# Transformer layer with stick-breaking attention, gated convolution and gated MLP

A Trainium2 kernel in Tile, and a series of changes to it. Each change is traced through the code, then its result is given.

The kernel computes one layer over 512 tokens and 16 meta tokens, with features on the partitions. Each large product splits weights and activations into an F32R high part and a remainder and issues three matmuls per k-tile and output part, while most weights of the input projections stream through the tags `raw`, `whi` and `wlo`. After each k-tile of a `product`, `tick()` lowers the counts in `waiting` and calls deferred work such as `x_scale`, the `finish` of `qk_norm` and `attend`, so the place of that work in the code lies amid the matmuls of a later product. Temporaries pass through small rings: tags `e` and `e2` of `tmp` have two slots, tag `r` has three, and `sh` and `sl` of `apool` have one each. The engines are ordered by the tracked reads and writes of tiles and by the release of slots; the output projection and a seven-product block scheme for the MLP follow.

## The inputs

The reference program's inputs, by name, type and shape:

~~~text
x: float32 [1, 512, 2048]
meta_tokens: float32 [16, 2048]
g_mix: float32 [1, 2048]
w_in: float32 [1, 2048, 6144]
g_q: float32 [1, 128]
g_k: float32 [1, 128]
conv_w: float32 [1, 3, 1024]
g_attn_out: float32 [1, 1024]
g_conv_out: float32 [1, 1024]
w_out: float32 [1, 2048, 2048]
g_ffn: float32 [1, 2048]
w_gate: float32 [1, 2048, 5632]
w_up: float32 [1, 2048, 5632]
w_down: float32 [1, 5632, 2048]
~~~

## The kernel

This version passes the check below.

~~~python
import math
from contextlib import ExitStack
import concourse.bass as bass
import concourse.tile as tile
from concourse import mybir
from concourse.masks import make_identity
from concourse._compat import with_exitstack
F32 = mybir.dt.float32
F32R = mybir.dt.float32r
AF = mybir.ActivationFunctionType
ALU = mybir.AluOpType
PSUM = bass.MemoryType.PSUM
P = 128
D = 2048
SEQ = 512
META = 16
L = META + SEQ
HEADS = 8
FF = 5632
KT = D // P
FT = FF // P
CHUNKS = (4, 6, 6, 6)
T2 = SEQ // 2
EPS = 1e-6
Q0 = [0, 112, 240, 368, 496]
@with_exitstack
def hybrid_layer(ctx: ExitStack, tc: tile.TileContext, xT, w_in, w_out, w_gu, w_down, vecs, out):
    nc = tc.nc
    ve, sc, gp, pe = nc.vector, nc.scalar, nc.gpsimd, nc.tensor
    def open_pool(name, bufs=1, **kw):
        return tc.alloc_tile_pool(name=name, bufs=bufs, reuse_waits="tile", **kw)
    keep = ctx.enter_context(tc.tile_pool(name="keep", bufs=1))
    npool = open_pool("npool", side="right")
    wpool = open_pool("wpool", side="right")
    const = open_pool("const", side="right")
    tmp = open_pool("tmp", side="right")
    pp = open_pool("pp", 2, space=PSUM)
    sm = open_pool("sm", 4, space=PSUM)
    n_tmp = [0]
    def t512(cols=SEQ, tag="t", bufs=6):
        n_tmp[0] += 1
        return tmp.tile([P, cols], F32, tag=tag, bufs=bufs, name=f"tmp{n_tmp[0]}")
    def small(name):
        return sm.tile([P, 512], F32, tag="sm", name=name)
    vec = keep.tile([P, 75], F32, name="vec")
    gp.dma_start(vec, vecs)
    sc.preload_act_table_set("natural_log_exp_and_others")
    g_mix, g_ffn = vec[:, 0:16], vec[:, 16:32]
    g_att, g_cnv = vec[:, 32:40], vec[:, 40:48]
    g_q, g_k = vec[:, 48:49], vec[:, 49:50]
    cw = vec[:, 50:74]
    ones = const.tile([P, P], F32, name="ones")
    ve.memset(ones, 1.0)
    one = const.tile([P, 1], F32, name="one")
    ve.memset(one, 1.0)
    warm = small("warm")
    for i in range(10):
        pe.matmul(warm[:, :P], ones, ones, start=True, stop=True)
    ident = const.tile([P, P], F32, name="ident")
    make_identity(nc, ident)
    later = const.tile([P, P], F32, name="later")
    gp.affine_select(
        out=later, in_=ones, pattern=[[-1, P]], compare_op=ALU.is_gt, fill=0.0, base=0,
        channel_multiplier=1,
    )
    carry = const.tile([P, P], F32R, name="carry")
    ve.tensor_copy(carry, later)
    ve.tensor_copy(carry[0:1, :], ones[0:1, :])
    ones_r = keep.tile([P, P], F32R, name="ones_r")
    ve.tensor_copy(ones_r, ones)
    later_r = const.tile([P, P], F32R, name="later_r")
    ve.tensor_copy(later_r, later)
    gq_s = const.tile([P, 1], F32, name="gq_s")
    ve.tensor_scalar(gq_s, g_q, 1.0 / math.sqrt(P), None, ALU.mult)
    stream = []
    OUT_TILES = [k + 8 * half for k in range(8) for half in (1, 0)]
    def plan_w(src, n):
        stream.append((src, n))
    FIRST = ((0, 2), (2, 4), (4, 8), (8, 12), (12, 16))
    for a, b in FIRST:
        for c in (8, 0):
            plan_w(w_in[c, a // 8][:, (a % 8) * P : (a % 8 + b - a) * P], b - a)
    for j in range(HEADS):
        for c in (8 + j, j, 16 + j)[0 if j else 2 :]:
            for b in range(2):
                plan_w(w_in[c, b], 8)
    for j in range(HEADS):
        for c in (32 + j, 40 + j, 24 + j):
            for b in range(2):
                plan_w(w_in[c, b], 8)
    for b in range(2):
        plan_w(w_out[OUT_TILES[0], b], 8)
    raws, ready, taken = [], [], [0]
    SUB, AHEAD = 4, 4
    subs = [(i, a, min(a + SUB, n)) for i, (_, n) in enumerate(stream) for a in range(0, n, SUB)]
    def load_raw(pool=wpool, cols=8 * P, **kw):
        i = len(raws)
        src, n = stream[i]
        raws.append(pool.tile([P, cols], F32, name=f"raw{i}", **kw))
        tc.keep_in_program_order(nc.sync.dma_start(raws[i][:, : n * P], src))
    def prepare():
        i, a, b = subs[len(ready)]
        with tc.high_priority():
            if i == len(raws):
                load_raw(tag="raw", bufs=2)
            raw, c = raws[i][:, a * P : b * P], (b - a) * P
            hi = wpool.tile([P, SUB * P], F32R, tag="whi", bufs=AHEAD + 1, name=f"whi{i}_{a}")
            lo = wpool.tile([P, SUB * P], F32R, tag="wlo", bufs=AHEAD + 1, name=f"wlo{i}_{a}")
            sc.copy(hi[:, :c], raw)
            ve.tensor_tensor(lo[:, :c], raw, hi[:, :c].bitcast(F32), ALU.subtract)
        ready.append((hi, lo, b - a))
    def next_w():
        i = taken[0]
        taken[0] += 1
        while len(ready) < min(len(subs), i + 1 + AHEAD):
            prepare()
        hi, lo, n = ready[i]
        return [(hi[:, k * P : (k + 1) * P], lo[:, k * P : (k + 1) * P]) for k in range(n)]
    waiting = []
    def after(k_tiles, work):
        waiting.append([k_tiles, work])
    def tick():
        for w in waiting:
            w[0] -= 1
        while any(w[0] <= 0 for w in waiting):
            w = next(w for w in waiting if w[0] <= 0)
            waiting.remove(w)
            w[1]()
    def product_steps(parts, acts, n):
        k, last = 0, n - 1
        while k <= last:
            for wh, wl in next_w():
                ah, al = acts[k]
                for ps, a, b in parts:
                    pe.matmul(ps, wh, ah[:, a:b], start=k == 0, stop=False)
                for ps, a, b in parts:
                    pe.matmul(ps, wh, al[:, a:b], start=False, stop=False)
                for ps, a, b in parts:
                    pe.matmul(ps, wl, ah[:, a:b], start=False, stop=k == last)
                k += 1
                tick()
            yield
    def product(parts, acts):
        for _ in product_steps(parts, acts, len(acts)):
            pass
    def split(hi, lo, src, eng=ve):
        sc.copy(hi, src)
        eng.tensor_tensor(lo, src, hi.bitcast(F32), ALU.subtract)
    def rsqrt(dst, v, n, y=None, t=None, eng=ve):
        y = t512(n, "r", 3) if y is None else y
        t = t512(n, "r", 3) if t is None else t
        sc.activation(y[:, :n], v, AF.Ln)
        sc.activation(y[:, :n], y[:, :n], AF.Exp, scale=-0.5)
        eng.tensor_tensor(t[:, :n], y[:, :n], y[:, :n], ALU.mult)
        eng.tensor_tensor(t[:, :n], t[:, :n], v, ALU.mult)
        eng.tensor_scalar(t[:, :n], t[:, :n], -0.5, 1.5, ALU.mult, ALU.add)
        eng.tensor_tensor(dst, y[:, :n], t[:, :n], ALU.mult)
    def square_sum(acc, src, first, s=None):
        if first:
            sc.activation(acc, src, AF.Square)
        else:
            s = t512(src.shape[-1], "r", 3)[:, : src.shape[-1]] if s is None else s
            sc.activation(s, src, AF.Square)
            gp.tensor_tensor(acc, acc, s, ALU.add)
    oapool = open_pool("oapool")
    rpool = open_pool("rpool", side="right")
    xpool = open_pool("xpool", KT, side="right")
    raw_first = open_pool("raw_first", side="right")
    H = L // 2
    n_hl = []
    accs = [rpool.tile([P, L], F32, name=f"acc_x{i}") for i in range(2)]
    acc = accs[0]
    ms, r, eps_r2, r2 = accs[1], rpool.tile([P, L], F32, name="r"), accs[1], acc
    def x_scale():
        ve.tensor_tensor(acc, acc, accs[1], ALU.add)
        for a in (0, H):
            ps = small(f"ssx{a}")
            pe.matmul(ps[:, :H], ones, acc[:, a : a + H], start=True, stop=True)
            ve.tensor_scalar(ms[:, a : a + H], ps[:, :H], 1.0 / D, EPS, ALU.mult, ALU.add)
        rsqrt(r, ms, L)
        gp.tensor_scalar(eps_r2, ms, EPS, 0.0, ALU.mult, ALU.add)
        gp.tensor_tensor(r2, r, r, ALU.mult)
    xts = []
    def load_x(k):
        xts.append(xpool.tile([P, L], F32, tag="xt", name=f"xt{k}"))
        nc.sync.dma_start(xts[k], xT[k])
    def split_x(k):
        nh = npool.tile([P, L], F32R, tag=f"nh{k}", name=f"nh{k}")
        nl = npool.tile([P, L], F32R, tag=f"nl{k}", name=f"nl{k}")
        g = g_mix[:, k : k + 1]
        sc.activation(nh, xts[k], AF.Copy, scale=g)
        ve.scalar_tensor_tensor(nl, xts[k], g, nh.bitcast(F32), ALU.mult, ALU.subtract)
        n_hl.append((nh, nl))
    def square_x(k):
        if k < 2:
            sc.activation(accs[k], xts[k], AF.Square)
        else:
            s = t512(L, "r", 3)
            sc.activation(s, xts[k], AF.Square)
            ve.tensor_tensor(accs[k % 2], accs[k % 2], s, ALU.add)
    def halves(ps, n):
        return ps[:, :, :n]
    def two(t):
        return t.rearrange("p (a b) -> p a b", a=2)
    def read_qk(ps, g, cols):
        raw = t512(L, "e", 2)[:, :cols]
        s = t512(L, "e2", 2)[:, :cols]
        raw_v, s_v = (raw, s) if cols == SEQ else (two(raw), two(s))
        sc.activation(s_v, ps, AF.Square)
        sc.activation(raw_v, ps, AF.Copy, scale=g)
        return raw, s, cols
    pk0 = pp.tile([P, 2, 512], F32, tag="pp", name="pk0")
    pq0 = pp.tile([P, 2, 512], F32, tag="pp", name="pq0")
    steps = [
        product_steps([(pk0[:, 0, :H], 0, H), (pk0[:, 1, :H], H, L)], n_hl, KT),
        product_steps([(pq0[:, 0, :], META, L)], n_hl, KT),
    ]
    for a, b in FIRST:
        for i in range(2):
            load_raw(raw_first, (b - a) * P)
            if a == i == 0:
                load_x(0)
        for k in range(max(a, 1), b):
            load_x(k)
    for a, b in FIRST:
        for k in range(a, b):
            split_x(k)
        for step in steps:
            next(step)
    read_k0, read_q0 = read_qk(halves(pk0, H), g_k, L), read_qk(pq0[:, 0, :], gq_s, SEQ)
    for k in range(KT):
        square_x(k)
    after(14, x_scale)
    raw_first.release()
    xpool.release()
    apool = open_pool("apool", side="right")
    kns = [apool.tile([P, 640], F32, name=f"kn{i}") for i in range(1)]
    for t in kns:
        gp.memset(t[:, L:640], 0.0)
    oapool.tile([P, 48], F32, name="pad_oa")
    acc_c = oapool.tile([P, SEQ], F32, name="acc_c")
    acc_a = oapool.tile([P, SEQ], F32, name="acc_a")
    def o_slots(pool, name):
        t = pool.tile([P, 2 * HEADS * SEQ], F32R, name=name)
        return t.rearrange("p (h a t) -> p h a t", h=HEADS, a=2)
    oa_all = o_slots(oapool, "oa")
    oa = []
    def qk_norm(read, dst, parts_of, name):
        raw, s, cols = read
        sh = apool.tile([P, L], F32R, tag="sh", name=f"sh_{name}")[:, :cols]
        sl = apool.tile([P, L], F32R, tag="sl", name=f"sl_{name}")[:, :cols]
        cuts = [(0, cols)] if cols == SEQ else [(0, H), (H, L)]
        split(sh, sl, s)
        def finish():
            v = t512(L, "v", 2)[:, :cols]
            for a, b in cuts:
                q = small(f"ss_{name}{a}")[:, : b - a]
                pe.matmul(q, ones_r, sh[:, a:b], start=True, stop=False)
                pe.matmul(q, ones_r, sl[:, a:b], start=False, stop=True)
                ve.scalar_tensor_tensor(
                    v[:, a:b], q, 1.0 / P, eps_r2[:, L - cols + a : L - cols + b], ALU.mult, ALU.add
                )
            y = t512(L, "e2", 2)[:, :cols]
            rsqrt(y, v, cols)
            ve.tensor_tensor(dst, raw, y, ALU.mult)
            hi, lo, n = parts_of
            split(hi, lo, dst[:, :n])
        return finish
    SEG = [(0, 512), (512, 912), (912, 1344)]
    def head(h):
        if h:
            pk = pp.tile([P, 2, 512], F32, tag="pp", name=f"pk{h}")
            product([(pk[:, 0, :H], 0, H), (pk[:, 1, :H], H, L)], n_hl)
        read = read_qk(halves(pk, H), g_k, L) if h else read_k0
        kn = kns[0]
        kh = apool.tile([P, 384], F32R, tag="kh", name=f"kh{h}")
        kl = apool.tile([P, 384], F32R, tag="kl", name=f"kl{h}")
        after(8 if h else 17, qk_norm(read, kn[:, :L], (kh, kl, 384), f"k{h}"))
        if h:
            pq = pp.tile([P, 2, 512], F32, tag="pp", name=f"pq{h}")
            product([(pq[:, 0, :], META, L)], n_hl)
        read = read_qk(pq[:, 0, :], gq_s, SEQ) if h else read_q0
        qn = apool.tile([P, SEQ], F32, tag="qn", name=f"qn{h}")
        qh = apool.tile([P, SEQ], F32R, tag="qh", name=f"qh{h}")
        ql = apool.tile([P, SEQ], F32R, tag="ql", name=f"ql{h}")
        after(9 if h else 21, qk_norm(read, qn, (qh, ql, SEQ), f"q{h}"))
        pv = pp.tile([P, 2, 512], F32, tag="pp", name=f"pv{h}")
        product([(pv[:, 0, :H], 0, H), (pv[:, 1, :H], H, L)], n_hl)
        vt = t512(L, "e", 2)
        ve.tensor_tensor(two(vt[:, :L]), halves(pv, H), two(r), ALU.mult)
        after(6 if h else 15, lambda: attend(h, kn, kh, kl, qn, qh, ql, vt))
    def attend(h, kn, kh, kl, qn, qh, ql, vt):
        ta, tb = small(f"va{h}"), small(f"vb{h}")
        for b in range(4):
            pe.transpose(ta[:, b * P : (b + 1) * P], vt[:, b * P : (b + 1) * P], ident)
        pe.transpose(tb[:16, :P], vt[:, 512:L], ident)
        vh = apool.tile([P, 384], F32R, tag="vh", name=f"vh{h}")
        vl = apool.tile([P, 384], F32R, tag="vl", name=f"vl{h}")
        v32 = apool.tile([P, 256], F32, tag="v32", name=f"v32{h}")
        split(vh, vl, ta[:, :384])
        ve.tensor_copy(v32[:, :P], ta[:, 384:512])
        ve.tensor_copy(v32[:16, P:], tb[:16, :P])
        zs = []
        for b in range(3):
            z = small(f"z{h}_{b}")
            kk, q0 = slice(b * P, (b + 1) * P), Q0[b]
            n = SEQ - q0
            pe.matmul(z[:, :n], kh[:, kk], qh[:, q0:], start=True, stop=False)
            pe.matmul(z[:, :n], kh[:, kk], ql[:, q0:], start=False, stop=False)
            pe.matmul(z[:, :n], kl[:, kk], qh[:, q0:], start=False, stop=True)
            zs.append(z)
        z = zs[2]
        pe.matmul(z[:, 272:416], kn[:, 384:512], qn[:, 368:], start=True, stop=True)
        pe.matmul(z[:, 416:432], kn[:, 512:640], qn[:, 496:], start=True, stop=True)
        lw = apool.tile([P, 1344], F32, tag="lw", name=f"lw{h}")
        sp = apool.tile([P, 1344], F32, tag="sp", name=f"sp{h}")
        lb = apool.tile([P, 1344], F32, tag="lb", name=f"lb{h}")
        def causal(t, s):
            regions = {0: [(0, 112, 16)], 1: [(0, P, 0)], 2: [(0, P, 0), (272, 400, 0), (416, 432, 0)]}
            for a, b, base in regions[s]:
                v = t[:, SEG[s][0] + a : SEG[s][0] + b]
                gp.affine_select(
                    out=v, in_=v, pattern=[[1, b - a]], compare_op=ALU.is_gt, fill=0.0,
                    base=base, channel_multiplier=-1,
                )
        hl, ws = [None] * 3, [None] * 3
        for s in (2, 1, 0):
            a, b = SEG[s]
            z = zs[s][:, : b - a]
            sc.activation(lw[:, a:b], z, AF.Abs)
            sc.activation(lw[:, a:b], lw[:, a:b], AF.Exp, scale=-1.0)
            sc.activation(lw[:, a:b], lw[:, a:b], AF.Ln, bias=one[:, 0:1])
            ve.scalar_tensor_tensor(sp[:, a:b], z, 0.0, lw[:, a:b], ALU.max, ALU.add)
            ve.scalar_tensor_tensor(lb[:, a:b], z, 0.0, lw[:, a:b], ALU.min, ALU.subtract)
            causal(sp, s)
            th = apool.tile([P, b - a], F32R, tag=f"th{s}", name=f"sph{h}_{s}")
            tl = apool.tile([P, b - a], F32R, tag=f"tl{s}", name=f"spl{h}_{s}")
            split(th, tl, sp[:, a:b])
            hl[s] = (th, tl)
            if s == 2:
                late = lw[:, a : a + 288]
                ve.tensor_copy(late[:, :P], sp[:, 1184:1312])
                ve.tensor_tensor(late[:, P:144], sp[:, 1312:1328], sp[:, 1328:1344], ALU.add)
                gp.memset(late[:, 144:272], 0.0)
                ve.tensor_copy(late[:, 272:], sp[:, 1328:1344])
                bh = apool.tile([P, 288], F32R, tag="bh", name=f"bh{h}")
                bl = apool.tile([P, 288], F32R, tag="bl", name=f"bl{h}")
                split(bh, bl, late)
            else:
                gp.memset(lw[0:1, a : a + Q0[s + 1] - Q0[s]], 0.0)
        def sums(s):
            a, b = SEG[s]
            th, tl = hl[s]
            c = small(f"c{h}_{s}")
            if s == 2:
                pe.matmul(c[:, :432], later_r, th, start=True, stop=False)
                pe.matmul(c[:, :432], later_r, tl, start=False, stop=False)
                pe.matmul(c[:, P:416], ones_r, bh, start=False, stop=False)
                pe.matmul(c[:, P:416], ones_r, bl, start=False, stop=True)
            else:
                pe.matmul(c[:, : b - a], carry, th, start=True, stop=False)
                pe.matmul(c[:, : b - a], carry, tl, start=False, stop=True)
            if s:
                n, (a0, b0) = SEQ - Q0[s], SEG[s - 1]
                th, tl = hl[s - 1]
                ve.tensor_tensor(lw[0:1, b0 - n : b0], c[0:1, :n], sp[0:1, a : a + n], ALU.add)
                split(th[0:1, :], tl[0:1, :], lw[0:1, a0:b0])
                after(6, lambda: sums(s - 1))
            ve.tensor_tensor(lb[:, a:b], lb[:, a:b], c[:, : b - a], ALU.subtract)
            sc.activation(lw[:, a:b], lb[:, a:b], AF.Exp)
            causal(lw, s)
            n = (512, 400, 272)[s]
            th = apool.tile([P, b - a], F32R, tag=f"th{s}", name=f"wh{h}_{s}")
            tl = apool.tile([P, b - a], F32R, tag=f"tl{s}", name=f"wl{h}_{s}")
            split(th[:, :n], tl[:, :n], lw[:, a : a + n])
            ws[s] = (th[:, :n], tl[:, :n])
            if s == 0:
                after(11, lambda: mix(ws))
        def mix(ws):
            o = small(f"o{h}")
            for b in range(3):
                kk, q0 = slice(b * P, (b + 1) * P), Q0[b]
                th, tl = ws[b]
                pe.matmul(o[:, q0:], vh[:, kk], th, start=b == 0, stop=False)
                pe.matmul(o[:, q0:], vh[:, kk], tl, start=False, stop=False)
                pe.matmul(o[:, q0:], vl[:, kk], th, start=False, stop=False)
            pe.matmul(o[:, Q0[3] :], v32[:, :P], lw[:, 1184:1328], start=False, stop=False)
            pe.matmul(o[:, Q0[4] :], v32[:16, P:], lw[:16, 1328:1344], start=False, stop=True)
            g = g_att[:, h : h + 1]
            oh, ol = oa_all[:, h, 0], oa_all[:, h, 1]
            sc.activation(oh, o, AF.Copy, scale=g)
            ve.scalar_tensor_tensor(ol, o, g, oh.bitcast(F32), ALU.mult, ALU.subtract)
            square_sum(acc_a, o, h == 0)
            oa.append((oh, ol))
        after(14, lambda: sums(2))
    for h in range(HEADS):
        head(h)
    def token_scale(acc, dst, count, name, work, eng=ve):
        sh, sl, v, y, t = work
        split(sh, sl, acc, eng)
        ps = small(f"ss_{name}")
        pe.matmul(ps, ones_r, sh, start=True, stop=False)
        pe.matmul(ps, ones_r, sl, start=False, stop=True)
        ve.tensor_scalar(v, ps, 1.0 / count, EPS, ALU.mult, ALU.add)
        rsqrt(dst, v, SEQ, y, t, eng)
    def scale_a():
        sh, sl = (tmp.tile([P, SEQ], F32R, tag=t, bufs=2, name=f"{t}_a") for t in ("e", "e2"))
        token_scale(acc_a, acc_a, 1024, "a", (sh, sl, t512(SEQ, "v", 2)[:, :SEQ], None, None))
    C0, CH = 12, (L - 12) // 2
    oc = []
    for j in range(HEADS):
        pc = pp.tile([P, 2, 512], F32, tag="pp", name=f"pc{j}")
        product([(pc[:, 0, :CH], C0, C0 + CH), (pc[:, 1, :CH], C0 + CH, L)], n_hl)
        cu = t512(2 * CH, "e", 2)[:, : 2 * CH]
        ve.tensor_tensor(two(cu), halves(pc, CH), two(r2[:, C0:]), ALU.mult)
        pu = pp.tile([P, 2, 512], F32, tag="pp", name=f"pu{j}")
        product([(pu[:, 0, :CH], C0, C0 + CH), (pu[:, 1, :CH], C0 + CH, L)], n_hl)
        ve.tensor_tensor(two(cu), halves(pu, CH), two(cu), ALU.mult)
        y = t512(SEQ, "e2", 2)[:, :SEQ]
        sc.activation(y, cu[:, 2 : 2 + SEQ], AF.Copy, scale=cw[:, 3 * j : 3 * j + 1])
        for t in (1, 2):
            ve.scalar_tensor_tensor(
                y, cu[:, 2 + t : 2 + t + SEQ], cw[:, 3 * j + t : 3 * j + t + 1], y, ALU.mult, ALU.add
            )
        pb = pp.tile([P, 2, 512], F32, tag="pp", name=f"pb{j}")
        product([(pb[:, 0, :], META, L)], n_hl)
        gb = t512(SEQ, "v", 2)[:, :SEQ]
        ve.tensor_tensor(gb, pb[:, 0, :], r[:, META:], ALU.mult)
        gp.tensor_tensor(y, y, gb, ALU.mult)
        g = g_cnv[:, j : j + 1]
        if j == 0:
            assert not waiting
            after(10, scale_a)
            apool.release()
            ocpool = open_pool("ocpool")
            oc_all = o_slots(ocpool, "oc")
        oh, ol = oc_all[:, j, 0], oc_all[:, j, 1]
        sc.activation(oh, y, AF.Copy, scale=g)
        ve.scalar_tensor_tensor(ol, y, g, oh.bitcast(F32), ALU.mult, ALU.subtract)
        square_sum(acc_c, y, j == 0)
        oc.append((oh, ol))
    ps_out = [pp.tile([P, 2, 512], F32, tag="pp", name="po0")]
    product([(ps_out[0][:, 0, :], 0, SEQ)], oa)
    product([(ps_out[0][:, 1, :], 0, SEQ)], oc)
    assert not waiting and len(ready) == taken[0] == len(subs)
    rpool.release()
    tmp.release()
    const.release()
    wpool.release()
    npool.release()
    hpool = open_pool("hpool", side="right")
    sw = open_pool("sw", side="right")
    acc_h = hpool.tile([P, SEQ], F32, name="acc_h")
    hpool.tile([P, 24], F32, name="pad_h")
    pairs = []
    def gate_up(f):
        return 8, [w_gu[n, f, k] for k in range(2) for n in range(2)]
    def two_down(j, n):
        return 2 * n, [
            w_down[4 * j + m : 4 * j + m + 3 : 2, k, :, : n * P].rearrange("t p c -> p t c") for k in range(2) for m in range(2)
        ]
    for f in range(FT):
        pairs.append(gate_up(f))
    k0 = CHUNKS[0]
    for j in range(KT // 4):
        pairs.append(two_down(j, k0))
    for n in CHUNKS[1:]:
        for j in range(KT // 2):
            pairs.append((n, [w_down[2 * j + m, k][:, k0 * P : (k0 + n) * P] for k in range(2) for m in range(2)]))
        k0 += n
    quads, sums, split_w, used = {}, {}, [], [0]
    S_AHEAD = 2
    ORDER = ("21", "11", "12", "22")
    WIDE = 2 * KT - 2
    def load_quad(i, q):
        if i < len(pairs):
            n, srcs = pairs[i]
            quads[i, q] = sw.tile([P, 8 * P], F32, tag=f"b{q}", name=f"b{q}_{i}")[:, : n * P]
            src, dst = srcs[("11", "12", "21", "22").index(q)], quads[i, q]
            if len(src.shape) == 3:
                dst = dst.rearrange("p (t c) -> p t c", t=2)
            nc.sync.dma_start(dst, src)
    wide = []
    def load_wide():
        i = len(wide)
        q = ORDER[(i + 2) % 4]
        if i < WIDE:
            wide.append(sw.tile([P, 8 * P], F32, tag=f"b{q}", name=f"wide{i}"))
            nc.sync.dma_start(wide[i], w_out[OUT_TILES[1 + i // 2], i % 2])
        else:
            wide.append(None)
            load_quad(0, q)
    def split_quad(src, n):
        t = sw.tile([P, 2, 8 * P], F32R, tag="s", bufs=S_AHEAD + 1, name=f"s{len(split_w)}")
        hi, lo = (t[:, i, : n * P] for i in range(2))
        sc.copy(hi, src)
        ve.tensor_tensor(lo, src, hi.bitcast(F32), ALU.subtract)
        split_w.append((hi, lo))
    def add_quads(i, name, a, b):
        n = pairs[i][0]
        sums[name] = sw.tile([P, 8 * P], F32, tag="sum", bufs=2, name=f"{name}_{i}")[:, : n * P]
        ve.tensor_tensor(sums[name], a, b, ALU.add)
    def add_t3(i, b):
        add_quads(i, "t3", b["12"], b["22"])
        load_quad(i + 1, "12")
    def add_last(i, b):
        ve.tensor_tensor(sums["t2"], sums["t2"], b["21"], ALU.add)
        load_quad(i + 1, "21")
    FIRST_ORDER = (5, 0, 1, 2, 3, 4, 6)
    def prepare_pair():
        if len(split_w) < WIDE:
            with tc.high_priority():
                split_quad(wide[len(split_w)], 8)
                load_wide()
            return
        i, s = divmod(len(split_w) - WIDE, 7)
        if i == len(pairs):
            return
        n = pairs[i][0]
        if i == 0:
            s = FIRST_ORDER[s]
        with tc.high_priority():
            b = {q: quads[i, q] for q in ("11", "12", "21", "22") if (i, q) in quads}
            if s == 0:
                split_quad(b["11"], n)
                add_quads(i, "t1", b["11"], b["12"])
                load_quad(i + 1, "11")
            elif s == 1:
                split_quad(sums["t1"], n)
                sums["t2"] = sums["t1"]
                ve.tensor_tensor(sums["t2"], sums["t2"], b["22"], ALU.add)
                if i:
                    add_t3(i, b)
            elif s == 2:
                split_quad(sums["t2"], n)
                if not i:
                    add_t3(i, b)
            elif s == 3:
                split_quad(b["22"], n)
                load_quad(i + 1, "22")
            elif s == 4:
                split_quad(sums["t3"], n)
            elif s == 5:
                split_quad(b["21"], n)
                if i:
                    add_last(i, b)
            else:
                if not i:
                    add_last(i, b)
                split_quad(sums["t2"], n)
    def prepare_ahead(n):
        while len(split_w) < min(WIDE + 7 * len(pairs), used[0] + n):
            prepare_pair()
    def wide_product(ps, acts):
        prepare_ahead(1 + S_AHEAD)
        hi, lo = split_w[used[0]]
        used[0] += 1
        for k, (ah, al) in enumerate(acts):
            kk = slice(k * P, (k + 1) * P)
            pe.matmul(ps, hi[:, kk], ah, start=k == 0, stop=False)
            pe.matmul(ps, hi[:, kk], al, start=False, stop=False)
            pe.matmul(ps, lo[:, kk], ah, start=False, stop=k == 7)
            tick()
    def block_product(ps, act, start):
        prepare_ahead(1 + S_AHEAD)
        i = (used[0] - WIDE) // 7
        hi, lo = split_w[used[0]]
        used[0] += 1
        m = ps.shape[-1] // T2
        n = pairs[i][0] // m
        for j in range(m):
            p, skip = ps[:, j * T2 : (j + 1) * T2], m > 1 or not start
            for k in range(n):
                kk = slice((j * n + k) * P, (j * n + k + 1) * P)
                pe.matmul(p, hi[:, kk], act[:, 0, k], start=start and j == k == 0, stop=False, skip_group_check=skip)
                pe.matmul(p, hi[:, kk], act[:, 1, k], start=False, stop=False, skip_group_check=skip)
                pe.matmul(p, lo[:, kk], act[:, 0, k], start=False, stop=k == n - 1, skip_group_check=skip)
    def pair_product(acts, c1, c2, fourth=None):
        i, cols = (used[0] - WIDE) // 7, c1.shape[-1]
        def bank(name):
            return xyz.tile([P, 512], F32, tag=name, name=f"{name}{i}")[:, :cols]
        def side(name):
            n = {"p1": 0, "p5": 1, "u2": 2}[name]
            if cols == T2 or not n:
                return sides[:, n * T2 : n * T2 + cols]
            return c2[:, 2 - n]
        y, z, x = bank("y"), bank("z"), bank("x")
        p1, p5, u2 = side("p1"), side("p5"), side("u2")
        if not i:
            block_product(y, acts[5], True)
        block_product(x, acts[0], True)
        sc.copy(p1, x)
        block_product(z, acts[1], True)
        sc.copy(p5, z)
        block_product(x, acts[2], False)
        sc.copy(u2, x)
        block_product(z, acts[3], False)
        ve.scalar_tensor_tensor(c2[:, 0], z, -1.0, u2, ALU.mult, ALU.subtract)
        if fourth:
            fourth()
        block_product(x, acts[4], False)
        ve.scalar_tensor_tensor(c2[:, 1], x, -1.0, p5, ALU.mult, ALU.subtract)
        if i:
            block_product(y, acts[5], True)
        ve.tensor_tensor(c1[:, 0], y, p1, ALU.add)
        block_product(x, acts[6], False)
        return x
    dram = ctx.enter_context(tc.tile_pool(name="dram", bufs=1, space=bass.MemoryType.DRAM))
    fpool = open_pool("fpool", side="right")
    hbuf = open_pool("hbuf", side="right")
    def slots(pool, dt, m, n, name, **kw):
        c = 2 * m * n * T2
        t = pool.tile([P, c + 64], dt, name=name, **kw)
        t = t[:, 4 : 4 + c].rearrange("p (s a k t) -> p s a k t", s=m, a=2, k=n)
        return [t[:, s] for s in range(m)]
    def slot(pool, dt, n, tag, name):
        return slots(pool, dt, 1, n, name, tag=tag)[0]
    def pad(pool, n):
        pool.tile([P, n // 4], F32, name=f"pad_{pool.name}")
    acts = {}
    for i in (0, 1, 2, 5):
        acts[i] = slot(fpool, F32R, 8, f"f{i}", f"f{i}")
    pad(fpool, 160)
    fx = {i: dram.tile([P, 2, 8, T2], F32R, name=f"fx{i}") for i in (3, 4, 6)}
    for _ in range(4):
        load_wide()
    def wide_tmp(tag, dt=F32, bufs=1):
        n_tmp[0] += 1
        return hbuf.tile([P, SEQ], dt, tag=tag, bufs=bufs, name=f"w{n_tmp[0]}")
    def scale_c():
        v = hbuf.tile([P, 2 * SEQ], F32, tag="st", name="scale_v")
        w = (wide_tmp("t1", F32R), wide_tmp("t2", F32R), wide_tmp("h", bufs=2), v[:, :SEQ], wide_tmp("s"))
        token_scale(acc_c, acc_c, 1024, "c", w)
    after(3, scale_c)
    for i, j in enumerate(OUT_TILES):
        hj = wide_tmp("h", bufs=2)
        gp.dma_start(hj, xT[j][:, META:])
        if i + 1 < KT:
            ps_out.append(pp.tile([P, 2, 512], F32, tag="pp", name=f"po{i + 1}"))
            wide_product(ps_out[i + 1][:, 0, :], oa)
            wide_product(ps_out[i + 1][:, 1, :], oc)
        ps = ps_out[i]
        t1, t2 = wide_tmp("t1"), wide_tmp("t2")
        half, k = divmod(j, 8)
        if half == 1:
            src = hbuf.tile([P, 8, T2], F32, tag="src", name=f"src{k}")
        def residual(eng):
            ve.tensor_tensor(t1, ps[:, 0, :], acc_a, ALU.mult)
            eng.tensor_tensor(hj, hj, t1, ALU.add)
            ve.tensor_tensor(t2, ps[:, 1, :], acc_c, ALU.mult)
            eng.tensor_tensor(hj, hj, t2, ALU.add)
            sc.activation(src[:, 2 * half : 2 * half + 2], two(hj), AF.Copy, scale=g_ffn[:, j : j + 1])
        def split_f(s, i):
            split(acts[s][:, 0, k], acts[s][:, 1, k], src[:, i])
        def mixed_blocks():
            split_f(0, 0)
            ve.tensor_tensor(src[:, 4], src[:, 3], src[:, 1], ALU.subtract)
            split_f(1, 4)
            ve.scalar_tensor_tensor(src[:, 5], src[:, 4], -1.0, src[:, 0], ALU.mult, ALU.subtract)
            split_f(2, 5)
            ve.scalar_tensor_tensor(src[:, 6], src[:, 5], -1.0, src[:, 2], ALU.mult, ALU.subtract)
            ve.tensor_tensor(src[:, 7], src[:, 0], src[:, 1], ALU.subtract)
        if i == KT - 1:
            with tc.high_priority(1 << 20):
                residual(ve)
                square_sum(acc_h, hj, False, wide_tmp("s"))
                mixed_blocks()
            ocpool.release()
            oapool.release()
            fp = open_pool("fp")
            sides = fp.tile([P, 3 * T2], F32, name="sides")
            rings_p = {0: open_pool("ring_0")}
            pad(rings_p[0], 32)
            rings, n_ring, ring = {}, [6], {}
            groups = {0: (0, 1), 1: (1, 2), 3: (1, 1), 4: (1, 1), 5: (1, 1), 6: (2, 1), 7: (2, 5)}
            def new_places(i):
                p, m = groups[i]
                for n, t in enumerate(slots(rings_p[p], F32R, m, 6, f"ring{i}", tag=f"ring{i}")):
                    ring[i + n] = t
            def ring_place():
                n_ring[0] += 1
                return ring[(n_ring[0] - 1) % 12]
            new_places(0)
            fpool_last = open_pool("fpool_last")
            acts[3], acts[4] = slots(fpool_last, F32R, 2, 8, "f34")
            acts[6] = slot(fpool_last, F32R, 8, "f6", "f6")
            for s, n in ((3, 7), (4, 7), (6, 8)):
                for part in range(2):
                    gp.dma_start(acts[s][:, part, :n], fx[s][:, part, :n], max_dma_last_dim=4096)
            split_f(3, 6)
            split_f(4, 7)
        else:
            residual(gp if half else ve)
            if half:
                split_f(5, 2)
                st = hbuf.tile([P, 2, 2, T2], F32R, tag="st", name=f"st{j}")[:, :, 0]
                split(st[:, 0], st[:, 1], src[:, 3])
                gp.dma_start(fx[6][:, :, k], st)
            else:
                mixed_blocks()
                st = hbuf.tile([P, 2, 2, T2], F32R, tag="st", name=f"st{j}")
                split(st[:, 0], st[:, 1], src[:, 6:8])
                for n, s in enumerate((3, 4)):
                    gp.dma_start(fx[s][:, :, k], st[:, :, n])
        if i < KT - 1:
            square_sum(acc_h, hj, i == 0, wide_tmp("s"))
        (gp if i < KT - 1 else nc.sync).dma_start(out[j], hj)
    assert not waiting
    acts = [acts[s] for s in range(7)]
    hbuf.release()
    sm.release()
    pp.release()
    xyz = open_pool("xyz", 2, space=PSUM)
    sm = open_pool("sm2", 1, space=PSUM)
    apool = open_pool("apool")
    def h_scale():
        w = apool.tile([P, 5, SEQ], F32R, tag="s5", name="work_r")
        a, b = apool.tile([P, 2, SEQ], F32, tag="odd", name="work_a"), apool.tile([P, SEQ], F32, tag="even", name="work_b")
        with tc.high_priority(1 << 20):
            token_scale(acc_h, acc_h, D, "h", (w[:, 0], w[:, 1], a[:, 0], a[:, 1], b), gp)
    r_h = two(acc_h)
    fd = [[dram.tile([P, 2, n, T2], F32R, name=f"fd{c}_{s}") for s in range(7)] for c, n in enumerate(CHUNKS)]
    at = [(c, k) for c, n in enumerate(CHUNKS) for k in range(n)]
    def store_acts(blks, n, slots, kp):
        t = apool.tile([P, 2, n, T2], F32R, tag=f"s{n}", name=f"s{kp}_{n}")
        split(t[:, 0], t[:, 1], blks)
        c, k = at[kp]
        for i, s in enumerate(slots):
            if kp < FT // 2 - 1:
                gp.dma_start(fd[c][s][:, :, k], t[:, :, i])
            else:
                nc.sync.dma_start(fd[c][s][:, :, k].bitcast(F32), t[:, :, i].bitcast(F32))
    even = [None]
    def gate(f, g1, u1, x):
        if f < 2 * CHUNKS[0]:
            ve.tensor_tensor(u1, u1, r_h, ALU.mult)
        sc.copy(g1[:, 1], x)
        ve.tensor_tensor(g1, g1, r_h, ALU.mult)
        sc.activation(g1, g1, AF.Silu)
        if f % 2 == 0:
            even[0] = even_f = apool.tile([P, 3, T2], F32, tag="even", name=f"even{f}")
            ve.tensor_tensor(even_f[:, 0:3:2], g1, u1, ALU.mult)
            ve.tensor_tensor(even_f[:, 1], even_f[:, 0], even_f[:, 2], ALU.subtract)
            store_acts(even_f[:, 0:2], 2, (0, 4), f // 2)
        else:
            even_f = even[0]
            odd = apool.tile([P, 5, T2], F32, tag="odd", name=f"odd{f}")
            ve.tensor_tensor(odd[:, 0:2], g1, u1, ALU.mult)
            ve.tensor_tensor(odd[:, 2], odd[:, 1], even_f[:, 2], ALU.subtract)
            ve.scalar_tensor_tensor(odd[:, 3], odd[:, 2], -1.0, even_f[:, 0], ALU.mult, ALU.subtract)
            ve.scalar_tensor_tensor(odd[:, 4], odd[:, 3], -1.0, odd[:, 0], ALU.mult, ALU.subtract)
            store_acts(odd, 5, (5, 6, 1, 2, 3), f // 2)
    def load_acts(c, s):
        if c < len(CHUNKS):
            n = CHUNKS[c]
            if c:
                rings[c, s] = ring_place()[:, :, :n]
            elif s:
                rings[c, s] = slot(first, F32R, n, f"first{s}", f"first{s}")
            else:
                rings[c, s] = ring[0][:, :, :n]
            for part in range(2):
                gp.dma_start(rings[c, s][:, part], fd[c][s][:, part], max_dma_last_dim=3072)
    for f in range(FT):
        g1 = apool.tile([P, 2, T2], F32, tag="c1", name=f"g{f}")
        u1 = apool.tile([P, 2, T2], F32, tag="c2", name=f"u{f}")
        x = pair_product(acts, g1, u1, None if f else h_scale)
        if f < FT - 1:
            gate(f, g1, u1, x)
        if f == 2 * CHUNKS[0] + 1:
            load_acts(0, 0)
    fpool.release()
    first = open_pool("ring_first", side="right")
    with tc.high_priority(1 << 20):
        for s in range(1, 7):
            load_acts(0, s)
    d_first = first.tile([P, 4, SEQ], F32, name="d_first")
    pad(first, 11936 - 8192)
    gate(FT - 1, g1, u1, x)
    apool.release()
    fpool_last.release()
    cpool = open_pool("cpool")
    d = cpool.tile([P, 4, SEQ], F32, name="d")
    rings_p[2] = open_pool("ring_b")
    new_places(6)
    new_places(7)
    def add_down(j, c):
        gp.dma_start(two(out[j]), c, accum_op=ALU.add)
    def part(c, n):
        return c[:, :, n * T2 : (n + 1) * T2]
    def down(c1, c2, acts, j, so_far):
        x = pair_product(acts, c1, c2)
        ve.tensor_tensor(c2, c2, r_h, ALU.mult)
        if so_far:
            ve.tensor_tensor(c2, c2, so_far[1], ALU.add)
            nc.sync.dma_start(two(out[2 * j + 1]), c2)
        else:
            add_down(2 * j + 1, c2)
        for k, src in enumerate((c1[:, 0], x)):
            ve.tensor_tensor(c1[:, k], src, r_h[:, k], ALU.mult)
            if so_far:
                ve.tensor_tensor(c1[:, k], c1[:, k], so_far[0][:, k], ALU.add)
        if so_far:
            nc.sync.dma_start(two(out[2 * j]), c1)
        else:
            add_down(2 * j, c1)
    for j in range(KT // 4):
        for s in range(2 * j - 2, 2 * j) if j else ():
            load_acts(1, s)
        c1, c2 = ((d, d_first)[j % 2][:, m : m + 2] for m in (0, 2))
        x = pair_product([rings[0, s] for s in range(7)], c1, c2)
        if j == KT // 4 - 1:
            first.release()
            rings_p[1] = open_pool("ring_a", side="right")
            for i in (1, 3, 4, 5):
                new_places(i)
            pad(rings_p[1], 160)
            load_acts(1, 6)
        sc.copy(c1[:, 1], x)
        for m, c in ((1, c2), (0, c1)):
            for n in range(2):
                add_down(4 * j + 2 * n + m, part(c, n))
    for c in range(1, len(CHUNKS)):
        for j in range(KT // 2):
            if 1 <= j <= 5:
                load_acts(c + 1, j - 1)
            c1, c2 = (two(d[:, j % 2 * 2 + m]) for m in range(2))
            so_far = None
            if c == len(CHUNKS) - 1 and j == KT // 2 - 1:
                hh = slots(rings_p[1], F32, 1, 6, "hh", tag="ring4")[0]
                so_far = [hh[:, :, n] for n in range(2)]
                for n in range(2):
                    gp.dma_start(so_far[n], two(out[2 * j + n]))
            down(c1, c2, [rings[c, s] for s in range(7)], j, so_far)
            if j == KT // 2 - 1:
                for s in (5, 6):
                    load_acts(c + 1, s)
    rings_p[2].release()
    cpool.release()
    rings_p[1].release()
    rings_p[0].release()
    fp.release()
    sm.release()
    xyz.release()
    sw.release()
    hpool.release()
def kernel(**inputs):
    import numpy as np
    import concourse.bacc as bacc
    from concourse.bass_utils import run_bass_kernel_spmd
    def a(name):
        return np.asarray(inputs[name])
    def tiles(w, rows):
        k, n = w.shape
        t = w.reshape(k // rows, rows // P, P, n // P, P).transpose(3, 0, 2, 1, 4)
        return np.ascontiguousarray(t).reshape(n // P, k // rows, P, rows)
    def cols(v):
        return v.reshape(-1, P).T
    xT = np.concatenate([a("meta_tokens"), a("x")[0]], axis=0).T
    down = a("w_down")[0].reshape(FT // 2, 2, P, KT, P).transpose(3, 1, 2, 0, 4)
    arrays = {
        "xT": np.ascontiguousarray(xT).reshape(KT, P, L),
        "w_in": tiles(a("w_in")[0], 1024),
        "w_out": tiles(a("w_out")[0], 1024),
        "w_gu": np.stack([tiles(a("w_gate")[0], 1024), tiles(a("w_up")[0], 1024)]),
        "w_down": np.ascontiguousarray(down).reshape(KT, 2, P, FT // 2 * P),
        "vecs": np.ascontiguousarray(
            np.concatenate(
                [
                    cols(a("g_mix")[0]),
                    cols(a("g_ffn")[0]),
                    cols(a("g_attn_out")[0]),
                    cols(a("g_conv_out")[0]),
                    cols(a("g_q")[0]),
                    cols(a("g_k")[0]),
                    a("conv_w")[0].reshape(3, HEADS, P).transpose(2, 1, 0).reshape(P, 3 * HEADS),
                    np.zeros((P, 1), np.float32),
                ],
                axis=1,
            )
        ),
    }
    nc = bacc.Bacc("TRN2", target_bir_lowering=False, num_devices=1)
    args = [nc.dram_tensor(n, v.shape, mybir.dt.from_np(v.dtype), kind="ExternalInput").ap() for n, v in arrays.items()]
    out = nc.dram_tensor("out_T", (KT, P, SEQ), F32, kind="ExternalOutput").ap()
    with tile.TileContext(nc) as tc:
        hybrid_layer(tc, *args, out)
    r = run_bass_kernel_spmd(nc, [arrays], core_ids=[0])
    got = r.results[0]["out_T"]
    return np.ascontiguousarray(got.reshape(D, SEQ).T).reshape(1, SEQ, D)
~~~

## The check

Each version is built for the chip and then run in the instruction-level simulator with its race detector on. The run must end, and the outputs must be finite and agree with the reference within bounds. A version can fail by a data race (a PSUM bank conflict among them), a semaphore race, a deadlock, NaN or inf, wrong values, a read of memory that it has not written, or a refusal by the build. The simulator fills memory that was never written with NaN and refuses most reads of bytes that still belong to an earlier tile. Tile gives a tile its slot at its first write; tiles of one tag take their slots in the order in which the code first writes them, while other ready work may be reordered; a deadlock over slots is found when the kernel is built.

## Change 1, to the kernel above

~~~diff
--- before.py
+++ after.py
@@ -207,8 +207,8 @@
         s = t512(L, "e2", 2)[:, :cols]
         raw_v, s_v = (raw, s) if cols == SEQ else (two(raw), two(s))
         sc.activation(s_v, ps, AF.Square)
-        sc.activation(raw_v, ps, AF.Copy, scale=g)
-        return raw, s, cols
+        last = sc.activation(raw_v, ps, AF.Copy, scale=g)
+        return raw, s, cols, last
     pk0 = pp.tile([P, 2, 512], F32, tag="pp", name="pk0")
     pq0 = pp.tile([P, 2, 512], F32, tag="pp", name="pq0")
     steps = [
@@ -228,9 +228,12 @@
         for step in steps:
             next(step)
     read_k0, read_q0 = read_qk(halves(pk0, H), g_k, L), read_qk(pq0[:, 0, :], gq_s, SEQ)
-    for k in range(KT):
+    for k in range(6):
         square_x(k)
-    after(14, x_scale)
+    with tc.issue_after(read_k0[3].ins):
+        for k in range(6, KT):
+            square_x(k)
+    after(16, x_scale)
     raw_first.release()
     xpool.release()
     apool = open_pool("apool", side="right")
@@ -246,7 +249,7 @@
     oa_all = o_slots(oapool, "oa")
     oa = []
     def qk_norm(read, dst, parts_of, name):
-        raw, s, cols = read
+        raw, s, cols = read[:3]
         sh = apool.tile([P, L], F32R, tag="sh", name=f"sh_{name}")[:, :cols]
         sl = apool.tile([P, L], F32R, tag="sl", name=f"sl_{name}")[:, :cols]
         cuts = [(0, cols)] if cols == SEQ else [(0, H), (H, L)]
@@ -275,7 +278,7 @@
         kn = kns[0]
         kh = apool.tile([P, 384], F32R, tag="kh", name=f"kh{h}")
         kl = apool.tile([P, 384], F32R, tag="kl", name=f"kl{h}")
-        after(8 if h else 17, qk_norm(read, kn[:, :L], (kh, kl, 384), f"k{h}"))
+        after(8 if h else 20, qk_norm(read, kn[:, :L], (kh, kl, 384), f"k{h}"))
         if h:
             pq = pp.tile([P, 2, 512], F32, tag="pp", name=f"pq{h}")
             product([(pq[:, 0, :], META, L)], n_hl)
@@ -283,7 +286,7 @@
         qn = apool.tile([P, SEQ], F32, tag="qn", name=f"qn{h}")
         qh = apool.tile([P, SEQ], F32R, tag="qh", name=f"qh{h}")
         ql = apool.tile([P, SEQ], F32R, tag="ql", name=f"ql{h}")
-        after(9 if h else 21, qk_norm(read, qn, (qh, ql, SEQ), f"q{h}"))
+        after(9 if h else 22, qk_norm(read, qn, (qh, ql, SEQ), f"q{h}"))
         pv = pp.tile([P, 2, 512], F32, tag="pp", name=f"pv{h}")
         product([(pv[:, 0, :H], 0, H), (pv[:, 1, :H], H, L)], n_hl)
         vt = t512(L, "e", 2)
~~~

The change makes `read_qk` also return its last activation, issues `square_x` for tiles 6 to 15 behind `read_k0`'s, and moves head 0's `x_scale` from 14 to 16 and its two `qk_norm` finishes to 20 and 22. Two things are to be checked: whether `x_scale` writes `r` before head 0's `vt` multiply reads it, and whether the `tc.issue_after` edges close no cycle with slots of `tmp`, `xpool` and `apool`.

The five ranges of `FIRST` cover all 16 k-tiles, so `steps` is spent before `after(16, x_scale)` registers. Head 0 skips its `if h:` products, so the first counted ticks are the 16 of its `pv` product, one per entry of `n_hl`. The sixteenth calls `x_scale` inside that product, so `rsqrt(r, ms, L)` precedes `vt = t512(L, "e", 2)` in the code and the multiply reads a written `r`.

The edges put the squares of tiles 6 to 15 on ScalarE behind the key's `Copy` activation. That activation reads `pk0`, fed by `split_x` and weights, and writes the first of two tag `e` slots. `xpool` has `KT` slots, so no `load_x` waits for a square. The squares' tag `r` tiles, on three slots, are freed by adds on VectorE, which the edges do not bind. `apool` takes released `xpool` space and waits for the squares; the activation uses no `apool` tile.

`x_scale` gives back its two tag `r` slots without `vt`, so the key finish can free tag `e`.

Verdict: it passes the check.

Result: the version passed the check.

## Change 2, on top of change 1

~~~diff
--- before.py
+++ after.py
@@ -228,12 +228,9 @@
         for step in steps:
             next(step)
     read_k0, read_q0 = read_qk(halves(pk0, H), g_k, L), read_qk(pq0[:, 0, :], gq_s, SEQ)
-    for k in range(6):
+    for k in range(KT):
         square_x(k)
-    with tc.issue_after(read_k0[3].ins):
-        for k in range(6, KT):
-            square_x(k)
-    after(16, x_scale)
+    after(14, x_scale)
     raw_first.release()
     xpool.release()
     apool = open_pool("apool", side="right")
@@ -278,7 +275,7 @@
         kn = kns[0]
         kh = apool.tile([P, 384], F32R, tag="kh", name=f"kh{h}")
         kl = apool.tile([P, 384], F32R, tag="kl", name=f"kl{h}")
-        after(8 if h else 20, qk_norm(read, kn[:, :L], (kh, kl, 384), f"k{h}"))
+        after(8 if h else 19, qk_norm(read, kn[:, :L], (kh, kl, 384), f"k{h}"))
         if h:
             pq = pp.tile([P, 2, 512], F32, tag="pp", name=f"pq{h}")
             product([(pq[:, 0, :], META, L)], n_hl)
~~~

The change removes the `tc.issue_after` block so that all `square_x` calls are unconstrained, returns `x_scale` to a count of 14, and moves head 0's key finish from 20 to 19. Two things are to be checked: whether `accs` and `eps_r2` are complete before the head 0 finishes read `eps_r2`, and whether `sh` and `sl` pass from the key to the query without a circular wait.

All 16 `square_x` calls precede `after(14, x_scale)`: tiles 0 and 1 write `accs[0]` and `accs[1]`, the other 14 add to them. On tick 14 of `pv`'s 16, `x_scale` sums both, writes `ms` (`accs[1]`) in two halves of 264 columns, lets `rsqrt` read it and scales it in place into `eps_r2` on GpSimd. The key finish on tick 19 and the query finish on tick 22 fall in `pk1`'s product, so their reads follow that last write in the code and wait for it.

`sh` and `sl` have one slot each in `apool`. Both `qk_norm` calls place their `split` before `pv`, key first, so the query's split waits until the key finish's four matmuls have read the key's pair. Those need `ones_r`, that pair and a `sm` slot. The key's `y` of tag `e2` takes the slot its own `s` left after its split. `pk1` uses the `pp` slot that `read_q0` emptied. Nothing in the key finish waits for a query tile, nor for `vt`, since `x_scale` on tick 14 writes `r` ahead of `vt` in the code and gives back its tag `r` slots, so the slots pass on.

Verdict: it passes the check.

Result: the version passed the check.

## Change 3, on top of change 1

~~~diff
--- before.py
+++ after.py
@@ -278,7 +278,7 @@
         kn = kns[0]
         kh = apool.tile([P, 384], F32R, tag="kh", name=f"kh{h}")
         kl = apool.tile([P, 384], F32R, tag="kl", name=f"kl{h}")
-        after(8 if h else 20, qk_norm(read, kn[:, :L], (kh, kl, 384), f"k{h}"))
+        after(8 if h else 19, qk_norm(read, kn[:, :L], (kh, kl, 384), f"k{h}"))
         if h:
             pq = pp.tile([P, 2, 512], F32, tag="pp", name=f"pq{h}")
             product([(pq[:, 0, :], META, L)], n_hl)
~~~

The change lowers the count after which head 0's key `qk_norm` finish runs from 20 to 19, with `x_scale` still at 16 and the query finish at 22. Two things are to be checked: whether `eps_r2` has its final value when the key finish reads it, and whether the slot of tag `e` that head 0's `vt` takes is freed by a finish that does not depend on `vt`.

`x_scale` runs on tick 16, the last of `pv`'s product, and the key finish on tick 19, three k-tiles into `pk1`. `eps_r2` is the tile `accs[1]`: it holds a sum of squares, then `ms`, and last the output of `gp.tensor_scalar(eps_r2, ms, EPS, 0.0, ALU.mult, ALU.add)`. These writes precede tick 19 in the code, so the finish's two `ve.scalar_tensor_tensor`, on columns 0 to 264 and 264 to 528, wait for GpSimd and read the final value.

Tag `e` has two slots, held by the `raw` tiles of `read_k0` and `read_q0`. The key finish frees the first with `ve.tensor_tensor(dst, raw, y, ALU.mult)`. Its `rsqrt` takes two of the three tag `r` slots. `x_scale` held two, but its closing multiply writes `r` ahead of `vt` in the code, so both come back without `vt`. The finish's other inputs are `ones_r`, `sh`, `sl` and `eps_r2`, and `pk1` fills the `pp` slot that `read_q0` emptied, not `pv`'s. The first `raw` is freed and `vt` gets its slot.

Verdict: it passes the check.

Result: the version passed the check.

## Change 4, to the kernel above

~~~diff
--- before.py
+++ after.py
@@ -275,7 +275,7 @@
         kn = kns[0]
         kh = apool.tile([P, 384], F32R, tag="kh", name=f"kh{h}")
         kl = apool.tile([P, 384], F32R, tag="kl", name=f"kl{h}")
-        after(8 if h else 17, qk_norm(read, kn[:, :L], (kh, kl, 384), f"k{h}"))
+        after(8 if h else 19, qk_norm(read, kn[:, :L], (kh, kl, 384), f"k{h}"))
         if h:
             pq = pp.tile([P, 2, 512], F32, tag="pp", name=f"pq{h}")
             product([(pq[:, 0, :], META, L)], n_hl)
~~~

The change raises the count after which head 0's key `qk_norm` finish runs from 17 to 19, leaving `x_scale` at 14 and the query finish at 21. Two things are to be checked: whether the key finish releases `sh` and `sl` ahead of the query finish's matmuls on PE, and whether `kn`, `kh` and `kl` are written before head 0's `attend` reads them.

`sh` and `sl` have one slot each, taken first by the key's `split`, then by the query's. On tick 19, three k-tiles into `pk1`, the key finish issues one matmul on `sh` and one on `sl` for each of its two cuts. These four need `ones_r`, the key's pair and a `sm` slot, nothing of the query, and with them done both slots are free. The query finish comes on tick 21, and its two matmuls read a pair that can be written only after that release.

The key finish writes `kn[:, :L]` and splits its first 384 columns into `kh` and `kl`. `attend` is registered after `pv`'s 16 ticks with a count of 15, so it is called on tick 31, and its matmuls on `kh`, `kl` and `kn` wait for those writes. Columns 528 to 639 of `kn` come from the `gp.memset` ahead of head 0.

`x_scale` on tick 14 writes `r` before `vt` reads it and returns its two tag `r` slots, so the key finish completes and frees the tag `e` slot for `vt`.

Verdict: it passes the check.

Result: the version passed the check.

## Change 5, on top of change 1

~~~diff
--- before.py
+++ after.py
@@ -233,7 +233,7 @@
     with tc.issue_after(read_k0[3].ins):
         for k in range(6, KT):
             square_x(k)
-    after(16, x_scale)
+    after(17, x_scale)
     raw_first.release()
     xpool.release()
     apool = open_pool("apool", side="right")
@@ -286,7 +286,7 @@
         qn = apool.tile([P, SEQ], F32, tag="qn", name=f"qn{h}")
         qh = apool.tile([P, SEQ], F32R, tag="qh", name=f"qh{h}")
         ql = apool.tile([P, SEQ], F32R, tag="ql", name=f"ql{h}")
-        after(9 if h else 22, qk_norm(read, qn, (qh, ql, SEQ), f"q{h}"))
+        after(9 if h else 23, qk_norm(read, qn, (qh, ql, SEQ), f"q{h}"))
         pv = pp.tile([P, 2, 512], F32, tag="pp", name=f"pv{h}")
         product([(pv[:, 0, :H], 0, H), (pv[:, 1, :H], H, L)], n_hl)
         vt = t512(L, "e", 2)
~~~

The change raises the count for `x_scale` from 16 to 17 and the count for head 0's query `qk_norm` finish from 22 to 23, with the key finish still at 20. Two things are to be checked: whether `eps_r2` is written before the key finish reads it, and whether `r` is written in the code before head 0's `vt` multiply, which follows the 16 ticks of the `pv` product, reads it.

The counts 17 for `x_scale` and 20 for the key finish are registered with no tick between, so `x_scale` is called three ticks earlier. Its `gp.tensor_scalar(eps_r2, ms, EPS, 0.0, ALU.mult, ALU.add)` needs `ms` and not `r`, so `eps_r2` is ready in time.

The `pv` product has 16 k-tiles and leaves `x_scale` one tick short. The `vt` multiply therefore comes first in the code, and the closing multiply of `rsqrt(r, ms, L)` must wait for its read of `r`. Until then that call's `y` and `t` hold two of the three tag `r` slots. `vt` needs a slot of tag `e`; both belong to the `raw` tiles of `read_k0` and `read_q0`.

The key finish frees the first `raw` only after its own `rsqrt`, whose `y` takes the third tag `r` slot and whose `t` finds none. The query finish draws on tag `r` after it. So `t` waits for the write of `r`, that for `vt`, `vt` for `raw`, and `raw` for `t`: a deadlock at build. The multiply's read of an unwritten `r` is a second fault.

Verdict: it deadlocks.

Result: the version deadlocked.

~~~text
DeadlockException: Deadlock detected!
Tile tmp19_640 (needed by I-641, InstTensorTensor from kernel.py::293) is waiting for a slot of tag 'e' of pool 'tmp' (bufs=2); all of that tag's slots are held by tmp1_447, tmp3_451.
Tile tmp25_701 (needed by I-704, InstTensorTensor from kernel.py::154) is waiting for a slot of tag 'r' of pool 'tmp' (bufs=3); all of that tag's slots are held by tmp20_662, tmp21_663, tmp24_700.
Tile raw18_1016 (needed by I-1017, InstDMACopy from kernel.py::100) is waiting for a slot of tag 'raw' of pool 'wpool' (bufs=2); all of that tag's slots are held by raw16_898, raw17_953.
Tile pq1_897 (needed by I-904, InstMatmult from kernel.py::135) is waiting for a slot of tag 'pp' of pool 'pp' (bufs=2); all of that tag's slots are held by pk1_642, pv0_523.
[cut]
~~~

## Change 6, on top of change 3

~~~diff
--- before.py
+++ after.py
@@ -233,7 +233,7 @@
     with tc.issue_after(read_k0[3].ins):
         for k in range(6, KT):
             square_x(k)
-    after(16, x_scale)
+    after(17, x_scale)
     raw_first.release()
     xpool.release()
     apool = open_pool("apool", side="right")
@@ -286,7 +286,7 @@
         qn = apool.tile([P, SEQ], F32, tag="qn", name=f"qn{h}")
         qh = apool.tile([P, SEQ], F32R, tag="qh", name=f"qh{h}")
         ql = apool.tile([P, SEQ], F32R, tag="ql", name=f"ql{h}")
-        after(9 if h else 22, qk_norm(read, qn, (qh, ql, SEQ), f"q{h}"))
+        after(9 if h else 23, qk_norm(read, qn, (qh, ql, SEQ), f"q{h}"))
         pv = pp.tile([P, 2, 512], F32, tag="pp", name=f"pv{h}")
         product([(pv[:, 0, :H], 0, H), (pv[:, 1, :H], H, L)], n_hl)
         vt = t512(L, "e", 2)
~~~

The change moves `x_scale` from a count of 16 to 17 and head 0's query `qk_norm` finish from 22 to 23, on a version whose key finish runs at 19. Two things are to be checked: whether `x_scale` is called before the code reaches head 0's `vt` multiply, which reads `r`, and whether `eps_r2` is final before the key finish uses it two ticks later.

The `pv` product runs over the 16 entries of `n_hl` and ticks 16 times; `vt = t512(L, "e", 2)` and its multiply follow. `x_scale`, at 17, is called one k-tile into `pk1`. In the code the read of `r` thus precedes its write, so the last line of `rsqrt(r, ms, L)`, `eng.tensor_tensor(dst, y[:, :n], t[:, :n], ALU.mult)`, waits for the `vt` multiply.

`eps_r2` needs `ms` and not `r`, so the key finish on tick 19 reads its final value and goes on to `rsqrt(y, v, cols)`. Of three tag `r` slots `x_scale` holds two, for its `y` and `t`, until `r` is written. The finish's inner `y` takes the third, and its `t` has none.

`vt` waits for a slot of tag `e`. The two slots hold the `raw` tiles of `read_k0`, which the key finish frees after that `rsqrt`, and of `read_q0`, whose finish on tick 23 takes tag `r` tiles behind the key's. The circle is `t`, the write of `r`, `vt`, `raw`, `t`, and the build finds the deadlock. Reading `r` unwritten is a second fault.

Verdict: it deadlocks.

Result: the version deadlocked.

~~~text
DeadlockException: Deadlock detected!
Tile tmp19_640 (needed by I-641, InstTensorTensor from kernel.py::293) is waiting for a slot of tag 'e' of pool 'tmp' (bufs=2); all of that tag's slots are held by tmp1_447, tmp3_451.
Tile tmp25_695 (needed by I-698, InstTensorTensor from kernel.py::154) is waiting for a slot of tag 'r' of pool 'tmp' (bufs=3); all of that tag's slots are held by tmp20_662, tmp21_663, tmp24_694.
Tile raw18_1016 (needed by I-1017, InstDMACopy from kernel.py::100) is waiting for a slot of tag 'raw' of pool 'wpool' (bufs=2); all of that tag's slots are held by raw16_898, raw17_953.
Tile pq1_897 (needed by I-904, InstMatmult from kernel.py::135) is waiting for a slot of tag 'pp' of pool 'pp' (bufs=2); all of that tag's slots are held by pk1_642, pv0_523.
[cut]
~~~
